# A change to a kernel

A Trainium2 kernel in raw Bass. Each change is traced through the code before it is run; then its result is given, and at the end why.

## The inputs

From the reference program:

~~~python
D_MODEL = 1024
BATCH = 1
SEQ = 256
DEPTH = 1
HEAD_DIM = 64
H_SB = 6
H_MOBA = 5
H_DSA = 5
W_SB = H_SB * HEAD_DIM
W_MOBA = H_MOBA * HEAD_DIM
W_DSA = H_DSA * HEAD_DIM
MOBA_BLOCK = 256
MOBA_TOPK = 3
MOBA_Q_CHUNK = 64
DSA_TOPK_MAX = 256
IDX_HEADS = 8
IDX_DIM = 64
Q_BLOCK = 128
D_FF = -(-8 * D_MODEL // (3 * 256)) * 256
N_BRANCH = 3
D_IN = 3 * W_SB + 3 * W_MOBA + 3 * W_DSA + IDX_HEADS * IDX_DIM + IDX_DIM + IDX_HEADS + N_BRANCH * D_MODEL
RMS_EPS = 1e-6
NEG_BIG = -1e30
ALIBI_HEADS = H_MOBA + H_DSA
kernel_name = "hybrid_sb_moba_dsa_adaln_sandwich"
_drawn_inputs = setup_inputs
def setup_inputs(seed: int = 0) -> dict:
    key = jax.random.key(seed)
    ks = jax.random.split(key, 16)
    nrm = lambda k, shape, s: jax.random.normal(k, shape, jnp.float32) * s
    L, D = DEPTH, D_MODEL
    return {
        "x": nrm(ks[0], (BATCH, SEQ, D), 1.0),
        "c": nrm(ks[1], (BATCH, D), 1.0),
        "w_ada": nrm(ks[2], (L, D, 6 * D), 0.5 * D ** -0.5),
        "b_ada": nrm(ks[3], (L, 6 * D), 0.01),
        "g_pre_mix": 1.0 + nrm(ks[4], (L, D), 0.02),
        "g_post_mix": 1.0 + nrm(ks[5], (L, D), 0.02),
        "w_in": nrm(ks[6], (L, D, D_IN), D ** -0.5),
        "b_gate": nrm(ks[7], (L, N_BRANCH * D), 0.01),
        "w_proj_sb": nrm(ks[8], (L, W_SB, D), W_SB ** -0.5),
        "w_proj_moba": nrm(ks[9], (L, W_MOBA, D), W_MOBA ** -0.5),
        "w_proj_dsa": nrm(ks[10], (L, W_DSA, D), W_DSA ** -0.5),
        "w_o": nrm(ks[11], (L, D, D), D ** -0.5),
        "g_pre_ffn": 1.0 + nrm(ks[12], (L, D), 0.02),
        "g_post_ffn": 1.0 + nrm(ks[13], (L, D), 0.02),
        "w_up": nrm(ks[14], (L, D, 2 * D_FF), D ** -0.5),
        "w_down": nrm(ks[15], (L, D_FF, D), D_FF ** -0.5),
    }
def setup_inputs(seed=0):
    import zlib
    import numpy as np
    out = dict(_drawn_inputs(seed))
    spreads = {}
    factors = {'b_ada': 2.875,
     'g_pre_mix': 2.873,
     'g_post_mix': 8.0,
     'b_gate': 21.505,
     'g_pre_ffn': 22.579,
     'g_post_ffn': 33.176}
    for name, (base, spread) in spreads.items():
        noise = np.random.default_rng([zlib.crc32(name.encode()), seed]).standard_normal(out[name].shape)
        drawn = base * np.exp(spread * noise) if base else spread * noise
        out[name] = __import__('jax').numpy.asarray(drawn.astype(out[name].dtype))
    for name, factor in factors.items():
        out[name] = (out[name] * factor).astype(out[name].dtype)
    return out
~~~

## The kernel

This version passes the check below. Parts that the changes do not touch are left out, as marked.

~~~python
from contextlib import ExitStack
import concourse.bass as bass
from concourse import mybir
F32 = mybir.dt.float32
F32R = mybir.dt.float32r
ALU = mybir.AluOpType
ACT = mybir.ActivationFunctionType
AX_X = mybir.AxisListType.X
P = 128
D = 1024
KC = D // P
S = 256
TT = S // P
HD = 64
H_SB, H_MB, H_DS, H_IX = 6, 5, 5, 8
# ... lines 16 to 19 left out
SCALE = HD ** -0.5
MASKED = -1e30
TAKEN = -3e38
LOWEST = -3.4e38
SLOPES = [2.0 ** (-8.0 * (i + 1) / (H_MB + H_DS)) for i in range(H_MB + H_DS)]
CAUSAL = 3 * P
BANK = 512
sizes = [W_SB] * 3 + [W_MB] * 3 + [W_DS] * 3 + [W_IX, HD, H_IX, 3 * D]
offs = [sum(sizes[:i]) for i in range(len(sizes))]
# ... lines 29 to 38 stand in the diff
N_PROJ = D // PROJ_COLS
B_PROJ = N_MIX
B_WO = B_PROJ + N_PROJ
B_FFN = B_WO + 2
FSTEP = 2 * P
N_FFN = FF // FSTEP
FIRST_BLOCK, FIRST_UNIT = 4, 10
# ... lines 46 to 48 left out
PORTION = [0, 3, 6, KC]
# ... lines 50 to 56 left out
def mix_units():
    units = []
    def features(b, tile, cols, base=0):
        for n, c in enumerate(range(0, cols, P)):
            units.append((b, "features", base + c, min(P, cols - c), tile + n))
    def tokens(b, what, base, cols, dest):
        for t in range(TT):
            units.append((b, what, base, cols, (t, dest)))
    def keys(b, tq, tk, cols):
        features(b, tk, cols - HD)
        units.append((b, "last head", cols - HD, P, (tk + cols // P, tq + cols // P)))
    units.append((0, "index keys and weights", 0, HD + H_IX, T_KIX))
    features(1, T_QIX, W_IX)
    features(2, T_QMB, W_MB - HD)
    heads = [(T_QMB + h // 2, HD * (h % 2)) for h in range(H_MB)] + [(T_KMB + h // 2, HD * (h % 2)) for h in range(H_MB)]
    for n in range(H_MB - 1, 2 * H_MB, 2):
        units.append((3, "two heads", HD * (n - H_MB), P, (heads[n], heads[n + 1])))
    tokens(4, "values", 0, W_MB, V_MB)
    features(5, T_QSB, W_SB)
    features(6, T_KSB, W_SB)
    tokens(7, "values", 0, W_SB, V_SB)
    features(8, T_QDS, W_DS - HD)
# ... lines 79 to 89 stand in the diff
BLOCK_DONE = UNITS_DONE + PROJ_DONE + WO_DONE
def y_done(t, n):
    return PROJ_DONE[-1] + 3 * t + 2 + n
O_CHUNK = {"mb": [3, 3, 4, 4, 7], "sb": [0, 0, 1, 1, 2, 2], "ds": [5, 5, 6, 6, 8]}
N_OCH = 9
FULL_OCH = 7
BRANCH_CHUNKS = {"sb": [0, 1, 2], "mb": [3, 4, 7], "ds": [5, 6, 8]}
HEADS = [("mb", h, T_QMB, T_KMB, V_MB) for h in range(H_MB)]
HEADS += [("sb", h, T_QSB, T_KSB, V_SB) for h in range(H_SB)]
HEADS += [("ds", h, T_QDS, T_KDS, V_DS) for h in range(H_DS)]
N_HEADS = len(HEADS)
HEAD_START = 14
HEAD_EVERY = 2
SCORES_AT = {HEAD_START + HEAD_EVERY * n: n for n in range(N_HEADS)}
EXP_AT = {u + 1: n for u, n in SCORES_AT.items()}
NORM_AT = {u + 2: n for u, n in SCORES_AT.items()}
SECOND_AT = {u + 3: n for u, n in SCORES_AT.items()}
PAIRS = [(n, n + 1) for n in range(N_HEADS - 1) if HEADS[n][0] == HEADS[n + 1][0] and HEADS[n][1] % 2 == 0]
OUTPUT_AT = {}
# ... lines 109 to 118 left out
SOFT_NO = {n: i for i, n in enumerate(n for n in range(N_HEADS) if HEADS[n][0] != "sb")}
SB_FIRST = H_MB
SB_NO = {n: i for i, n in enumerate(n for n in range(N_HEADS) if HEADS[n][0] == "sb")}
def z_place(n):
    branch, h = HEADS[n][0:2]
    if branch == "mb":
        return 2 + n % 2
    if branch == "sb":
        return 2 + h % 4
    return (5, 4, 2, 3, 2)[h]
Z_BEFORE = {n: max([m for m in range(n) if z_place(m) == z_place(n)], default=None) for n in range(N_HEADS)}
def softs_before(n):
    return sum(1 for m in SOFT_NO if m < n)
# ... lines 132 to 158 left out
VEC_GATE, VEC_ADA, VEC_PRE_MIX, VEC_POST_MIX, VEC_PRE_FFN, VEC_POST_FFN, VEC_END = (
    0, 3 * KC, 9 * KC, 10 * KC, 11 * KC, 12 * KC, 13 * KC)
SIGMOID_FROM = max(EXP_AT) + 1
# ... lines 162 to 175 left out
def decoder_layer(nc, x, c, w_ada, b_ada, g_pre_mix, g_post_mix, w_in, b_gate, w_proj_sb,
                  w_proj_moba, w_proj_dsa, w_o, g_pre_ffn, g_post_ffn, w_up, w_down, out):
    ctx = ExitStack()
    with ctx:
        def sb(name, shape, dt=F32, scope=ctx):
            return scope.enter_context(nc.sbuf_tensor(name, shape, dt))
        def sem(name):
            return ctx.enter_context(nc.semaphore(name))
        raw = [sb(f"raw{i}", [P, KC * BANK]) for i in range(2)]
        whi = [sb(f"whi{i}", [P, KC * BANK], F32R) for i in range(2)]
        wlo = [sb(f"wlo{i}", [P, KC * BANK], F32R) for i in range(2)]
# ... lines 187 to 206 left out
        qscale = sb("qscale", [P, 6])
        mix = ExitStack()
        v = sb("v", [P, TT, D], scope=mix)
        qk = sb("qk", [P, 3 * KC, S], scope=mix)
# ... lines 211 to 228 left out
        bufp = [sb(f"bufp{i}", [P, CAUSAL], scope=mix) for i in range(2)]
        buft = [sb(f"buft{i}", [P, CAUSAL], scope=mix) for i in range(2)]
        squares0 = [acc[:, D * t:D * (t + 1)] for t in range(TT)]
        htmp, rootrow = [b[:, 0:S] for b in bufp], buft[0][:, 0:S]
        smax = sb("smax", [P, 2, TT], scope=mix)
        ssum = sb("ssum", [P, 2, TT], scope=mix)
        mix.close()
        early = ExitStack()
        sb("early_pad", [P, (TT + 3 * KC // 4 + N_OCH // 4) * D + (N_OCH % 4 + FULL_OCH) * S], scope=early)
        wo_early = sb("wo_early", [P, 2, D], F32R, scope=early)
        wo_last = sb("wo_last", [P, 2, D], F32R, scope=early)
        early.close()
        gated_part = ExitStack()
        sb("prod_pad", [P, TT * D + (3 * KC + N_OCH + FULL_OCH) * S + 2 * D + BANK + 4 * CAUSAL + 4 * P + 2 * TT * 8 + VEC_END],
# ... lines 243 to 248 stand in the diff
        sp_cut = [[sb(f"sp_{name}{i}", [P, CAUSAL], F32R, scope=cut_part) for i in range(2)] for name in ("hi", "lo")]
        cut_part.close()
        start = ExitStack()
        ada = sb("ada", [P, KC, 2, ADA_COLS], scope=start)
        end_hi, end_lo = [[sb(f"end_{name}{i}", [P, CHUNK_COLS], F32R, scope=start) for i in range(2)] for name in ("hi", "lo")]
        start.close()
        ffn = ExitStack()
        gb = [None] + [sb(f"gb{g}", [P, D], scope=ffn) for g in (1, 2)]
        draw = [sb(f"draw{i}", [P, 2, D], scope=ffn) for i in range(2)]
        dhi = [sb(f"dhi{i}", [P, 2, D], F32R, scope=ffn) for i in range(2)]
        dlo = [sb(f"dlo{i}", [P, 2, D], F32R, scope=ffn) for i in range(2)]
# ... lines 260 to 265 left out
        bank = [psum[:, i, :] for i in range(8)]
        B_UNIT, B_Z, B_T, B_O, B_ADA = 0, 2, 4, 6, 7
        B_Y = ((6, 0), (4, 6))
        B_TURNED = (2, 4)
        B_UP = ((2, 3), (0, 1))
# ... lines 271 to 279 left out
        part_in = [sem(f"part_in{i}") for i in range(2)]
        raw_in = [sem(f"raw_in{i}") for i in range(2)]
        down_in = [sem(f"down_in{i}") for i in range(2)]
        x_in, c_in, stored = [sem(f"x_in{t}") for t in range(TT)], sem("c_in"), sem("stored")
        consts, qscale_set = sem("consts"), sem("qscale_set")
# ... lines 285 to 290 stand in the diff
        m_ready, m_turned = sem("m_ready"), sem("m_turned")
        c_ready = sem("c_ready")
        act_step, dve_step = sem("act_step"), sem("dve_step")
        ss_ready, var_ready, sqrt_ready, xn_ready = sem("ss_ready"), sem("var_ready"), sem("sqrt_ready"), sem("xn_ready")
        x_turned, h_act, h_dve, h_hi, h_lo = sem("x_turned"), sem("h_act"), sem("h_dve"), sem("h_hi"), sem("h_lo")
# ... lines 296 to 304 left out
        z_ready, max_ready, exp_ready, p_ready = sem("z_ready"), sem("max_ready"), sem("exp_ready"), sem("p_ready")
# ... lines 306 to 328 left out
        def chunk_view(bufs, ends, k):
            if k >= 6 and ends is not None:
                return ends[k - 6][:, :]
            if k >= 6:
                k -= 3
            return bufs[k // 3][:, CHUNK_COLS * (k % 3):CHUNK_COLS * (k % 3 + 1)]
        def first_place(u):
            return bank[u // 2][:, S * (u % 2):S * (u % 2 + 1)]
        def mod_columns(first, n):
# ... lines 338 to 343 stand in the diff
                return buf[:, 0:KC * n].rearrange("p (k n) -> p k n", n=n)
            if b < B_WO:
                return buf[:, 0:N_OCH * PROJ_COLS].rearrange("p (k n) -> p k n", n=PROJ_COLS)
            if b < B_FFN:
                return buf[:, :].rearrange("p (k n) -> p k n", n=D)
            return buf[:, :].rearrange("p (k n) -> p k n", n=BANK)
        def block_parts(b):
            every = slice(None)
            if b == 1:
                return [(P, every, slice(P * q, P * (q + 1))) for q in range(4)]
            if b < N_MIX or b >= B_FFN:
                return [(P, slice(2 * q, 2 * q + 2), every) for q in range(4)]
            if b < B_WO:
                return [(P, slice(0, 3), every), (P, slice(3, 5), every), (P, slice(5, FULL_OCH), every),
# ... lines 358 to 376 left out
        def _(sp):
# ... lines 378 to 380 left out
            def load_ada(g):
                c0, c1 = P * PORTION[g], P * PORTION[g + 1]
                for p in range(KC // 2):
                    if g:
                        sp.wait_ge(gemv, (KC // 2) * (g - 1) + p + 1)
                    for a in range(2):
                        sp.dma_start(ada[:, 2 * p:2 * p + 2, a, 0:c1 - c0],
                                     ada_dram[:, 2 * p:2 * p + 2, D * a + c0:D * a + c1]).then_inc(ada_in[p], 16)
# ... lines 389 to 397 left out
            def load(b):
                dst, arrived = raw[b % 2], raw_in[b % 2]
# ... lines 400 to 413 left out
                elif b < B_WO:
                    c0 = PROJ_COLS * (b - B_PROJ)
                    view = block_view(dst, b)
                    cols = slice(c0, c0 + PROJ_COLS)
# ... lines 418 to 465 left out
            for t in range(TT):
                for n in range(2):
                    cols = slice(BANK * n, BANK * (n + 1))
# ... lines 469 to 472 left out
        def _(pool):
# ... lines 474 to 537 left out
            pool.dma_start(gsum[0:1, :], b_ada[0:1, 5 * D:6 * D]).then_inc(gate_bias_in, 16)
            for k in range(KC):
                pool.wait_ge(gate_done, k + 1)
                pool.dma_start(gpart, ada_dram[:, k, 5 * D:6 * D]).then_inc(gate_in, 16)
        @block.scalar
        def _(act):
            steps = [0]
            def then(ins):
                steps[0] += 1
                ins.then_inc(act_step, 1)
                act.wait_ge(act_step, steps[0])
            def cut_hi(b, q):
                if q == 0:
# ... lines 551 to 553 left out
                    else:
                        act.wait_ge(units, hold(b))
                p, chunks, cols = block_parts(b)[q]
                act.activation(block_view(whi[b % 2], b)[0:p, chunks, cols], block_view(raw[b % 2], b)[0:p, chunks, cols],
                               ACT.Copy).then_inc(w_hi, 1)
            def cut_wo_hi(k):
                act.wait_ge(wo_in[k], 16)
                if k == 3:
                    act.wait_ge(units, hold(B_PROJ))
                elif k == 7:
                    act.wait_ge(m_turned, 2)
                elif k < 4:
                    act.wait_ge(units, hold(B_WO))
                elif k == 6:
                    act.wait_ge(units, hold(B_WO + 1))
                act.activation(wo_hi(k), wo_raw(k), ACT.Copy).then_inc(wo_hi_done, 1)
            def square_sum(j, n, src, squares):
                act.activation(squares, src, ACT.Square, accum_out=ssq[:, j, n:n + 1]).then_inc(ss_ready, 1)
            def root(j):
                act.wait_ge(var_ready, j + 1)
                act.activation(root_[:, j:j + 1], var[:, j:j + 1], ACT.Sqrt).then_inc(sqrt_ready, 1)
                act.activation(minus_half[:, j:j + 1], var[:, j:j + 1], ACT.Copy, scale=-0.5).then_inc(half_ready, 1)
            def load_roots():
                act.activation(warm[:, :], csil[:, 0:1], ACT.Sqrt, scale=0.0, bias=1.0)
            def modulate(t):
                act.wait_ge(x_turned, 2 * t + 1)
                act.wait_ge(col_ready, 3)
                for c in range(4):
                    act.activation(hx[:, t, c, :], bank[B_TURNED[t]][:, P * c:P * (c + 1)], ACT.Identity,
                                   bias=col[1][:, 8 + c:9 + c], scale=col[2][:, c:c + 1]).then_inc(h_act, 1)
            def cut_h(t):
                tokens = slice(P * t, P * (t + 1))
                for half, ready in enumerate((h_act, h_dve)):
                    act.wait_ge(ready, 4 * (t + 1))
                    act.activation(hhi[:, 4 * half:4 * half + 4, tokens], hx[:, t, 4 * half:4 * half + 4, :],
                                   ACT.Copy).then_inc(h_hi, 1)
            def keep_gain(g):
                act.wait_ge(gain_turned, g)
# ... lines 592 to 618 stand in the diff
                    if u == FIRST_GATE:
                        act.wait_ge(vec_ready, 1)
                    ins = act.activation(gates[:, dest, :], src[:, 0:S], ACT.Sigmoid if u >= SIGMOID_FROM else ACT.Identity,
                                         bias=vecs[:, VEC_GATE + dest:VEC_GATE + dest + 1])
                ins.then_inc(unit_read, 1)
# ... lines 624 to 635 left out
            act.activation(root_[:, 0:TT], var[:, 0:TT], ACT.Sqrt).then_inc(sqrt_ready, 2)
            for i in (0, 2):
                act.wait_ge(x_raw_turned, i + 1)
                act.activation(h32[:, 2 * i:2 * i + 2, :], turned_two(i), ACT.Copy).then_inc(x_kept_act, 1)
            def keep_row(g, c0, c1):
# ... lines 641 to 643 left out
                act.activation(mrow[:, P * c0:P * c1], bank[5][:, P * c0:P * c1], ACT.Copy).then_inc(row_kept, 1)
            def chunk_cut_hi(k, front):
                act.wait_ge((front_in if front else back_in)[k], 16)
                cols = front_cols(front)
                act.activation(chunk_view(whi, end_hi, k)[:, cols], chunk_view(raw, None, k)[:, cols], ACT.Copy).then_inc(w_hi, 1)
            def chunk_h_hi(k):
                act.wait_ge(mod_cols, columns_made(k))
                act.wait_ge(x_scaled, k + 1)
                act.activation(hhi[:, k, :], h32[:, k, :], ACT.Identity, bias=col[0][:, k:k + 1],
                               scale=col[0][:, KC + k:KC + k + 1]).then_inc(chunk_hi, 1)
            for k in range(KC):
# ... lines 655 to 665 left out
                else:
                    act.wait_ge(front_in[k], 16)
                    act.wait_ge(back_in[k], 16)
                    act.activation(chunk_view(whi, end_hi, k), chunk_view(raw, None, k), ACT.Copy).then_inc(w_hi, 2)
                    chunk_h_hi(k)
                if k == 2:
                    act.wait_ge(consts, 2)
                    act.activation(ones[:, :], neg1[:, :], ACT.Copy, scale=-1.0).then_inc(ones_set, 1)
                    act.activation(neg_all[:, :], neg1[:, :], ACT.Copy).then_inc(ones_set, 1)
# ... lines 675 to 680 left out
            for u in range(FIRST_UNIT, N_UNITS):
# ... lines 682 to 685 left out
                if u in EXP_AT and EXP_AT[u] in SB_NO:
                    n = EXP_AT[u]
                    act.wait_ge(z_ready, n + 1)
                    if SB_NO[n] == 0:
                        act.wait_ge(p_turned, softs_before(n))
                    z = bank[z_place(n)][:, 0:CAUSAL]
                    e = bufa[n % 2][:, :]
                    if n >= 2:
                        act.wait_ge(sums if n - 2 in SB_NO else p_ready, (SB_NO[n - 2] + 1) if n - 2 in SB_NO else SOFT_NO[n - 2] + 1)
                    then(act.activation(e, z, ACT.Abs))
                    then(act.activation(e, e, ACT.Exp, scale=-1.0))
                    act.activation(e, e, ACT.Ln, bias=1.0).then_inc(ln_ready, 1)
                take_unit(u)
                if u in NORM_AT and NORM_AT[u] in SB_NO:
                    n = NORM_AT[u]
                    act.wait_ge(sp_masked, 2 * (SB_NO[n] + 1))
                    act.activation(sp_cut[0][n % 2][:, :], bufp[n % 2][:, :], ACT.Copy).then_inc(sp_hi, 1)
                if u in LOGIT_PAIR_AT:
                    for h in (2 * LOGIT_PAIR_AT[u], 2 * LOGIT_PAIR_AT[u] + 1):
                        act.wait_ge(logits, h + 1)
                        if h >= 2:
                            act.wait_ge(score_added, TT * (h - 1))
                        act.activation(bufp[h % 2][:, :], bank[B_Z + h % 4][:, 0:CAUSAL], ACT.Relu).then_inc(relu_ready, 1)
                if u in EXP_AT and EXP_AT[u] in SOFT_NO:
                    n = EXP_AT[u]
                    branch, h = HEADS[n][0:2]
                    act.wait_ge(max_ready, SOFT_NO[n] + 1)
                    if n >= 2:
                        if n - 2 in SB_NO:
                            act.wait_ge(sums, SB_NO[n - 2] + 1)
                        else:
                            act.wait_ge(p_turned, SOFT_NO[n - 2] + 1)
                    for t, (c0, c1) in enumerate(((0, P), (P, CAUSAL))):
                        ins = act.activation(bufp[n % 2][:, c0:c1], bufa[n % 2][:, c0:c1], ACT.Exp,
                                             scale=SLOPES[2 * h + (branch == "ds")],
                                             bias=smax[:, n % 2, t:t + 1], accum_out=ssum[:, n % 2, t:t + 1])
                    ins.then_inc(exp_ready, 1)
                if u in OUTPUT_AT:
                    heads = OUTPUT_AT[u]
# ... lines 725 to 730 stand in the diff
                        act.wait_ge(o_ready, n - 1)
                    if n in SB_NO:
                        act.wait_ge(sums, SB_NO[n] + 1)
                        act.activation(buft[n % 2][:, :], bank[z_place(n)][:, 0:CAUSAL], ACT.Exp).then_inc(a_ready, 1)
                    else:
                        act.wait_ge(p_turned, SOFT_NO[n] + 1)
                        act.activation(buft[n % 2][:, :], bank[B_T][:, 0:CAUSAL], ACT.Copy).then_inc(pt_ready, 1)
                if u in GAIN_AT:
                    keep_gain(GAIN_AT[u])
                if SIGMOID_FROM <= u < SIGMOID_FROM + SIGMOID_BATCHES:
                    i = u - SIGMOID_FROM
                    if i == 0:
                        act.wait_ge(unit_read, SIGMOID_FROM)
                    tiles = slice(EARLY_GATES * i // SIGMOID_BATCHES, EARLY_GATES * (i + 1) // SIGMOID_BATCHES)
                    act.activation(gates[:, tiles, :], gates[:, tiles, :], ACT.Sigmoid).then_inc(sig_ready, 1)
            def merge_hi(f):
                act.wait_ge(merged, f + 1)
                act.wait_ge(units, N_UNITS)
                act.activation(hhi[:, f, :], h32[:, f, :], ACT.Copy).then_inc(m_hi, 1)
# ... lines 750 to 759 left out
            def second_up_hi(q):
                if q == 0:
                    act.wait_ge(raw_in[0], RAW_COUNT[0] + 32)
                    act.wait_ge(units, BLOCK_DONE[B_WO])
                act.activation(block_view(whi[1], B_FFN)[:, 2 * q:2 * q + 2, :],
                               block_view(raw[0], B_FFN)[:, 2 * q:2 * q + 2, :], ACT.Copy).then_inc(up_hi, 1)
            def cut_up_hi(i, part, q):
                if q == 0:
                    act.wait_ge(raw_in[part], RAW_COUNT[part] + 16 * (i + 2 - part))
                    act.wait_ge(up_done, 4 * (i - 1))
                act.activation(block_view(whi[part], B_FFN)[:, 2 * q:2 * q + 2, :],
                               block_view(raw[part], B_FFN)[:, 2 * q:2 * q + 2, :], ACT.Copy).then_inc(up_hi, 1)
            def cut_down_hi(i, slot, first=False):
# ... lines 773 to 775 left out
                act.activation(dhi[slot][:, :, :], draw[slot][:, :, :], ACT.Copy).then_inc(d_hi, 1)
            def norm_y(k, t):
                j = 2 + 2 * t if k == 0 else 6 + t
                for n in range(2):
                    if k == 0:
                        act.wait_ge(units, y_done(t, n))
# ... lines 782 to 810 left out
            def silu_tile(i, slot, j, whole):
                if whole:
                    act.wait_ge(up_done, 2 * (j + 1))
                    src = bank[j][:, 0:S]
                else:
                    act.wait_ge(gate_summed, 2 * (i - 1) + j + 1)
                    src = fsil[slot][:, j, :]
# ... lines 818 to 850 left out
        def _(dve):
            steps = [0]
            def then(ins):
                steps[0] += 1
                ins.then_inc(dve_step, 1)
                dve.wait_ge(dve_step, steps[0])
            def cut_lo(b, q):
                dve.wait_ge(w_hi, 4 * b + q + 1)
                p, chunks, cols = block_parts(b)[q]
# ... lines 860 to 894 left out
            def columns(g):
# ... lines 896 to 901 left out
                if g == 1:
                    ins = dve.tensor_tensor(first, first, vecs[:, VEC_POST_MIX:VEC_POST_MIX + KC], ALU.mult)
                else:
                    ins = dve.scalar_tensor_tensor(first, first, 1.0, vecs[:, VEC_PRE_FFN:VEC_PRE_FFN + KC], ALU.add, ALU.mult)
                then(ins)
                dve.sem_inc(col_ready, 1)
            def accumulate(n):
                g, k, a = ADA_PARTS[n]
                sums, part = acc[:, D * a:D * (a + 1)], ada_part[n % 2]
# ... lines 911 to 915 left out
                if k == 0:
                    ins = dve.tensor_scalar(sums, part, csil[:, 0:1], None, ALU.mult)
                else:
                    ins = dve.scalar_tensor_tensor(sums, part, csil[:, k:k + 1], sums, ALU.mult, ALU.add)
                ins.then_inc(acc_done, 1)
            def rows(g):
                dve.wait_ge(summed, g)
                dve.tensor_copy(mrow[:, :], bank[B_ADA][:, :]).then_inc(m_ready, 1)
            for i, (h, ds) in enumerate((h, ds) for ds in (0, 1) for h in (0, 2, 4)):
                for odd in range(2 if h < 4 else 1):
                    ins = dve.memset(qscale[HD * odd:HD * (odd + 1), i:i + 1], SCALE / SLOPES[2 * (h + odd) + ds])
# ... lines 927 to 956 left out
            def scale_x(c0, c1):
                i = c0 // 2
                dve.wait_ge(x_kept_dve if i % 2 else x_kept_act, i // 2 + 1)
                dve.tensor_tensor(h32[:, c0:c1, :], h32[:, c0:c1, :], rootrow[:, None, :].to_broadcast([P, c1 - c0, S]),
                                  ALU.mult).then_inc(x_scaled, c1 - c0)
# ... lines 962 to 965 left out
            def chunk_cut_lo(k, front):
                dve.wait_ge(w_hi, 2 * k + (1 if front else 2))
                cols = front_cols(front)
                dve.tensor_tensor(chunk_view(wlo, end_lo, k)[:, cols], chunk_view(raw, None, k)[:, cols],
                                  chunk_view(whi, end_hi, k)[:, cols].bitcast(F32), ALU.subtract).then_inc(w_lo, 1)
            def first_columns(k):
                dve.wait_ge(mod_first, portion_of(k) + 1)
                sums, base = mod_columns(True, 1), VEC_ADA + KC + k
                dve.tensor_scalar(col[0][:, KC + k:KC + k + 1], sums[:, 1, :], vecs[:, VEC_PRE_MIX + k:VEC_PRE_MIX + k + 1],
                                  vecs[:, base:base + 1], ALU.mult, ALU.add).then_inc(mod_cols, 1)
                dve.tensor_tensor(col[0][:, k:k + 1], sums[:, 0, :], vecs[:, VEC_ADA + k:VEC_ADA + k + 1], ALU.add).then_inc(mod_cols, 1)
            def other_columns(c0, c1):
                dve.wait_ge(mod_turned, portion_of(c0) + 1)
                n, sums = c1 - c0, mod_columns(False, c1 - c0)
                scale, base = col[0][:, KC + c0:KC + c1], VEC_ADA + KC + c0
                then(dve.tensor_tensor(scale, sums[:, 1, :], vecs[:, VEC_PRE_MIX + c0:VEC_PRE_MIX + c1], ALU.mult))
                dve.tensor_tensor(scale, scale, vecs[:, base:base + n], ALU.add).then_inc(mod_cols, 1)
                dve.tensor_tensor(col[0][:, c0:c1], sums[:, 0, :], vecs[:, VEC_ADA + c0:VEC_ADA + c1], ALU.add).then_inc(mod_cols, 1)
            def chunk_h(k):
# ... lines 985 to 988 left out
                dve.tensor_scalar(htmp[k % 2], h32[:, k, :], col[0][:, KC + k:KC + k + 1], col[0][:, k:k + 1],
                                  ALU.mult, ALU.add).then_inc(tmp_ready, 1)
            def chunk_rest(k):
                dve.wait_ge(tmp_ready, k + 1)
                dve.wait_ge(chunk_hi, k + 1)
                dve.tensor_tensor(hlo[:, k, :], htmp[k % 2], hhi[:, k, :].bitcast(F32), ALU.subtract).then_inc(chunk_lo, 1)
            for k in range(KC):
# ... lines 996 to 1003 left out
                else:
                    dve.wait_ge(w_hi, 2 * k + 2)
                    dve.tensor_tensor(chunk_view(wlo, end_lo, k), chunk_view(raw, None, k),
                                      chunk_view(whi, end_hi, k).bitcast(F32), ALU.subtract).then_inc(w_lo, 2)
                    chunk_rest(k)
# ... lines 1009 to 1017 stand in the diff
                    cut_wo_lo(k)
                if u == FIRST_UNIT:
                    dve.wait_ge(wix_turned, 1)
                    then(dve.tensor_copy(wix[:, :, :], bank[B_ADA][:, 0:TT * H_IX].rearrange("p (t h) -> p t h", t=TT)))
                    dve.sem_inc(wix_ready, 1)
                if u in LOGIT_PAIR_AT:
                    for h in (2 * LOGIT_PAIR_AT[u], 2 * LOGIT_PAIR_AT[u] + 1):
                        dve.wait_ge(relu_ready, h + 1)
                        if h:
                            dve.wait_ge(score_added, TT * h)
                        for t, (c0, c1) in enumerate(((0, P), (P, CAUSAL))):
                            w = wix[:, t, h:h + 1]
                            if h == 0:
                                ins = dve.tensor_scalar(score[:, c0:c1], bufp[0][:, c0:c1], w, 0.0, ALU.mult, ALU.add)
                            else:
                                ins = dve.scalar_tensor_tensor(score[:, c0:c1], bufp[h % 2][:, c0:c1], w, score[:, c0:c1],
                                                               ALU.mult, ALU.add)
                            ins.then_inc(score_added, 1)
                if u in OUTPUT_AT:
                    heads = OUTPUT_AT[u]
                    parts, ch = HD * len(heads), O_CHUNK[HEADS[heads[0]][0]][HEADS[heads[0]][1]]
                    dve.wait_ge(o_hi, heads[-1] + 1)
                    lo = olo[0:parts, ch, :] if ch < FULL_OCH else ohi[HD:P, ch, :]
                    dve.tensor_tensor(lo, bank[B_O][0:parts, 0:S], ohi[0:parts, ch, :].bitcast(F32),
                                      ALU.subtract).then_inc(o_lo, len(heads))
                if u in NORM_AT and NORM_AT[u] in SOFT_NO:
# ... lines 1044 to 1053 stand in the diff
                    dve.tensor_tensor(sp_cut[1][n % 2][:, :], bufp[n % 2][:, :], sp_cut[0][n % 2][:, :].bitcast(F32),
                                      ALU.subtract).then_inc(sp_lo, 1)
                if u in EXP_AT and EXP_AT[u] in SB_NO:
                    n = EXP_AT[u]
                    z = bank[z_place(n)][:, 0:CAUSAL]
                    i = SB_NO[n]
                    dve.wait_ge(ln_ready, i + 1)
                    if n >= 2:
                        if n - 2 in SB_NO:
                            dve.wait_ge(sums, SB_NO[n - 2] + 1)
                        else:
                            dve.wait_ge(p_turned, SOFT_NO[n - 2] + 1)
                    dve.scalar_tensor_tensor(bufp[n % 2][:, :], z, 0.0, bufa[n % 2][:, :], ALU.max, ALU.add).then_inc(sp_ready, 1)
                if u in SCORES_AT and SCORES_AT[u] in SOFT_NO:
# ... lines 1068 to 1072 left out
                    dve.wait_ge(z_ready, n + 1)
                    if n - 2 in SB_NO:
                        dve.wait_ge(sums, SB_NO[n - 2] + 1)
                    if n == 0:
                        dve.wait_ge(consts, 8)
                    for t, (c0, c1) in enumerate(((0, P), (P, CAUSAL))):
                        ins = dve.tensor_tensor_reduce(bufa[n % 2][:, c0:c1], z[:, c0:c1], reach(n)[:, c0:c1], 1.0, LOWEST,
                                                       ALU.add, ALU.max, smax[:, n % 2, t:t + 1])
                    then(ins)
                    dve.tensor_scalar(smax[:, n % 2, :], smax[:, n % 2, :], -slope, None, ALU.mult).then_inc(max_ready, 1)
                if u in ROUND_AT:
                    r = ROUND_AT[u]
                    src = score if r == 0 else work
# ... lines 1086 to 1088 left out
                    for t, c0, c1 in halves:
                        ins = dve.max(top8[:, t, :], src[:, c0:c1])
                    then(ins)
                    for t, c0, c1 in halves:
                        ins = dve.match_replace(work[:, c0:c1], top8[:, t, :], src[:, c0:c1], TAKEN)
# ... lines 1094 to 1105 left out
            def gate_tile(f):
                if f == 0:
                    dve.wait_ge(sig_ready, SIGMOID_BATCHES)
                    dve.wait_ge(unit_read, N_UNITS)
# ... lines 1110 to 1123 left out
            p, chunks, cols = block_parts(B_PROJ + 1)[3]
# ... lines 1125 to 1153 left out
            def add_residual(k, t):
                j = 2 + 2 * t if k == 0 else 6 + t
                halves = [slice(BANK * n, BANK * (n + 1)) for n in range(2)]
                def gain(n):
                    dve.wait_ge(ss_ready, 2 * j + n + 1)
                    ins = dve.tensor_tensor(xn[:, t, halves[n]], bank[B_Y[k][t] + n][:, :], gb[k + 1][:, halves[n]], ALU.mult)
# ... lines 1160 to 1243 left out
            for n in range(2):
                cols = slice(BANK * n, BANK * (n + 1))
# ... lines 1246 to 1249 left out
        def _(pe):
# ... lines 1251 to 1254 left out
            def row_products(g, p):
# ... lines 1256 to 1262 left out
                for odd in range(2):
                    for a in range(2):
                        p0 = 64 * odd + 32 * a
# ... lines 1266 to 1292 left out
            def first_unit(u, k, passes=(0, 1, 2)):
                b, what, c0, n, dest = UNITS[u]
# ... lines 1295 to 1320 left out
            def turn_x(t):
                for half, ready in enumerate((xn_ready, xn_other)):
                    pe.wait_ge(ready, t + 1)
                    for c in range(4 * half, 4 * half + 4):
                        dst = bank[B_TURNED[t] + half][:, P * (c % 4):P * (c % 4 + 1)]
                        mm = pe.transpose(dst, xn[:, t, P * c:P * (c + 1)], ident[:, :])
                    mm.then_inc(x_turned, 1)
            def unit(u):
                b, what, c0, n, dest = UNITS[u]
                if u < FIRST_UNIT + 2:
# ... lines 1331 to 1336 stand in the diff
                        pe.wait_ge(w_hi, 4 * b + k // 2 + 1)
                        pe.wait_ge(w_lo, 4 * b + k // 2 + 1)
                    if what != "values":
                        mm = three(bank[B_UNIT + u % 2][0:n, 0:S], [x[:, k, :] for x in w], [hhi[:, k, :], hlo[:, k, :]],
                                   k == 0, k == KC - 1)
                    else:
                        t = dest[0]
                        mm = three(bank[B_UNIT + u % 2][:, 0:n], [x[:, k, P * t:P * (t + 1)] for x in (hhi, hlo)],
                                   [x[:, k, :] for x in w], k == 0, k == KC - 1)
                mm.then_inc(units, 1)
            def query_major(heads, done):
                for dst, q, k, p0 in heads:
# ... lines 1349 to 1360 stand in the diff
                    if m is None:
                        pe.wait_ge(relu_ready, H_IX)
                    elif m in SB_NO:
                        pe.wait_ge(a_ready, SB_NO[m] + 1)
                    else:
                        pe.wait_ge(max_ready, SOFT_NO[m] + 1)
                    if z_place(n) == B_T:
                        pe.wait_ge(pt_ready, softs_before(SB_FIRST))
# ... lines 1369 to 1376 stand in the diff
                    pe.wait_ge(sp_lo, i + 1)
                    if i == 0:
                        pe.wait_ge(ones_set, 2)
                    z = bank[z_place(n)]
                    for s in (sp_cut[0][n % 2], sp_cut[1][n % 2]):
                        pe.matmul(z[:, 0:CAUSAL], tri[:, :], s[:, :], start=False, stop=False, skip_group_check=True)
                        mm = pe.matmul(z[:, P:S], neg_all[:, :], s[:, S:CAUSAL], start=False, stop=True, skip_group_check=True)
                    mm.then_inc(sums, 1)
                else:
                    i = SOFT_NO[n]
                    pe.wait_ge(p_ready, i + 1)
                    if i >= 1:
                        pe.wait_ge(pt_ready, i)
                    for m in range(n + 2):
                        if m < N_HEADS and z_place(m) == B_T and HEADS[m][0] == "ds":
                            pe.wait_ge(max_ready, SOFT_NO[m] + 1)
# ... lines 1393 to 1395 left out
            def output(heads):
                for n in heads:
                    if n in SB_NO:
                        pe.wait_ge(a_masked, 2 * (SB_NO[n] + 1))
                    else:
                        pe.wait_ge(pt_ready, SOFT_NO[n] + 1)
                if heads[0]:
                    pe.wait_ge(o_lo, heads[0])
                for keys in range(2):
                    for n in heads:
                        h, v0 = HEADS[n][1], HEADS[n][4]
                        p0, a = HD * (h % 2), buft[n % 2]
                        dst, cols = bank[B_O][p0:p0 + HD, :], slice(v0 + HD * h, v0 + HD * (h + 1))
                        if keys == 0:
                            pe.matmul(dst[:, 0:S], v[:, 0, cols], a[:, 0:S], start=True, stop=False, skip_group_check=True)
                        else:
                            pe.matmul(dst[:, P:S], v[:, 1, cols], a[:, S:CAUSAL], start=False, stop=True,
                                      skip_group_check=True).then_inc(o_ready, 1)
# ... lines 1414 to 1461 left out
            for k in range(KC):
# ... lines 1463 to 1469 left out
                for u in range(FIRST_UNIT):
                    mm = first_unit(u, k)
                    if k == KC - 1:
                        mm.then_inc(units, 1)
# ... lines 1474 to 1480 left out
            for u in range(FIRST_UNIT, N_UNITS):
                unit(u)
                if u == FIRST_UNIT:
                    pe.wait_ge(col_ready, 1)
                    for t in range(TT):
# ... lines 1486 to 1490 left out
                if u in TURN_AT:
                    turn_rows(TURN_AT[u])
                if u in GAIN_AT:
                    turn_gain(GAIN_AT[u])
                if u in LOGIT_PAIR_AT:
# ... lines 1496 to 1503 stand in the diff
                                 for h in (2 * j, 2 * j + 1)], logits)
                if u in OUTPUT_AT:
                    output(OUTPUT_AT[u])
                if u in SECOND_AT:
                    second(SECOND_AT[u])
                if u in TOGETHER_AT:
                    scores(TOGETHER_AT[u])
            for f in range(KC):
# ... lines 1512 to 1521 left out
                for i, branch in enumerate(("sb", "mb", "ds")):
                    dst = branches(f)[:, S * i:S * (i + 1)]
# ... lines 1524 to 1529 left out
                mm.then_inc(units, 1)
            def out_part(t, half, n, kk):
                k, cols = 4 * half + kk, slice(BANK * n, BANK * (n + 1))
# ... lines 1533 to 1538 left out
            for t in range(TT):
                if t == 1:
                    pe.wait_ge(unit_read, N_UNITS)
# ... lines 1542 to 1546 left out
                mm.then_inc(units, 1)
                for n in range(2):
# ... lines 1549 to 1552 left out
                    mm.then_inc(units, 1)
# ... lines 1554 to 1581 left out
            def up(i, slot, first):
# ... lines 1583 to 1585 left out
                for j in range(2):
# ... lines 1587 to 1590 left out
                    for a in range(2):
# ... lines 1592 to 1596 left out
                        dst = bank[B_UP[j][a]]
# ... lines 1598 to 1621 left out
            def gate_rows():
# ... lines 1623 to 1627 left out
                for n in range(2):
                    cols = slice(BANK * n, BANK * (n + 1))
# ... lines 1630 to 1652 left out
def kernel(**inputs):
# ... lines 1654 to 1659 left out
    for name in _INS:
        a = _np.ascontiguousarray(inputs[name])
        arrays[f"in_{name}_dram"] = a
        args.append(nc.dram_tensor(f"in_{name}_dram", a.shape, _mybir.dt.from_np(a.dtype), kind="ExternalInput").ap())
    for i, (shape, dtype) in enumerate(_OUTS):
        dt = _mybir.dt.from_np(_np.dtype(dtype))
        args.append(nc.dram_tensor(f"out_{i}_dram", shape, dt, kind="ExternalOutput").ap())
# ... lines 1667 to 1669 left out
~~~

## The check

Each version is built for the chip and then run in the instruction-level simulator with its race detector on. The run must end, and the outputs must be finite and agree with the reference within bounds. A version can fail by a data race, a semaphore race, a deadlock, NaN or inf, wrong values, a read of memory that it has not written, or a refusal by the build. The simulator fills memory that was never written with NaN and refuses most reads of bytes that still belong to an earlier tile.

## Change 1, to the kernel above

~~~diff
--- before.py
+++ after.py
@@ -29,10 +29,11 @@
 (O_QSB, O_KSB, O_VSB, O_QMB, O_KMB, O_VMB, O_QDS, O_KDS, O_VDS, O_QIX, O_KIX, O_WIX, O_GATE) = offs
 T_QIX, T_KIX, T_QMB, T_KMB, T_QSB, T_KSB, T_QDS, T_KDS = 0, 4, 5, 8, 11, 14, 17, 20
 V_MB, V_SB, V_DS = 0, W_MB, W_MB + W_SB
-GATE_BLOCKS = 3 * D // BANK
+GATE_COLS = 3 * P
+GATE_BLOCKS = 3 * D // GATE_COLS
 MIX_BLOCKS = [(O_KIX, HD + H_IX), (O_QIX, W_IX), (O_QMB, W_MB - HD), (O_KMB - HD, HD + W_MB), (O_VMB, W_MB),
               (O_QSB, W_SB), (O_KSB, W_SB), (O_VSB, W_SB), (O_QDS, W_DS - HD), (O_KDS - HD, HD + W_DS), (O_VDS, W_DS)]
-MIX_BLOCKS += [(O_GATE + BANK * i, BANK) for i in range(GATE_BLOCKS)]
+MIX_BLOCKS += [(O_GATE + GATE_COLS * i, GATE_COLS) for i in range(GATE_BLOCKS)]
 KEY_BLOCKS = (3, 9)
 N_MIX = len(MIX_BLOCKS)
 PROJ_COLS = 256
@@ -79,11 +80,17 @@
     keys(9, T_QDS, T_KDS, W_DS)
     tokens(10, "values", 0, W_DS, V_DS)
     for g in range(3 * D // P):
-        units.append((11 + g // 4, "gate", g % 4 * P, P, g))
+        units.append((11 + g * P // GATE_COLS, "gate", g * P % GATE_COLS, P, g))
     return units
 UNITS = mix_units()
 N_UNITS = len(UNITS)
 FIRST_GATE = N_UNITS - 3 * D // P
+LOW_UNITS = [n for n, u in enumerate(UNITS) if u[1] in ("two heads", "last head") or u[1] == "features" and u[4] >= T_QMB]
+LOW_TILES = [t + n for t in (T_QMB, T_KMB, T_QSB, T_KSB) for n in range(3)] + [T_QDS, T_QDS + 1, T_KDS, T_KDS + 1]
+LOW_SLOT = {t: i for i, t in enumerate(LOW_TILES)}
+LOW_SLOT.update({T_QDS + 2: LOW_SLOT[T_QMB], T_KDS + 2: LOW_SLOT[T_KMB]})
+def lows_until(u):
+    return sum(1 for n in LOW_UNITS if n <= u)
 UNITS_DONE = [max(n for n, u in enumerate(UNITS) if u[0] == b) + 1 for b in range(N_MIX)]
 PROJ_DONE = [N_UNITS + 2 * (i + 1) for i in range(N_PROJ)]
 WO_DONE = [PROJ_DONE[-1] + 4, PROJ_DONE[-1] + 6]
@@ -243,6 +250,10 @@
            scope=gated_part)
         prod = [sb(f"prod{i}", [P, 3, S], scope=gated_part) for i in range(2)]
         gated_part.close()
+        qk_part = ExitStack()
+        sb("qk_pad", [P, TT * D], scope=qk_part)
+        qk_hi = sb("qk_hi", [P, 3 * KC, S], F32R, scope=qk_part)
+        qk_part.close()
         cut_part = ExitStack()
         sb("cut_pad", [P, TT * D + (3 * KC + N_OCH + FULL_OCH) * S + 2 * D + BANK + 4 * CAUSAL + 4 * P + 2 * TT * 8 + VEC_END],
            scope=cut_part)
@@ -285,6 +296,7 @@
         w_hi, w_lo = sem("w_hi"), sem("w_lo")
         units = sem("units")
         unit_read = sem("unit_read")
+        unit_low, sum_inverse = sem("unit_low"), sem("sum_inverse")
         gemv = sem("gemv")
         acc_done = sem("acc_done")
         summed = sem("summed")
@@ -338,6 +350,23 @@
             return bank[7 if first else 6][:, 0:2 * n].rearrange("p (c a) -> p a c", a=2)
         def front_cols(front):
             return slice(0, Q_COLS) if front else slice(Q_COLS, CHUNK_COLS)
+        def qk_low(tile):
+            i = LOW_SLOT[tile]
+            return (whi + wlo)[i // 4][:, KC * GATE_COLS + S * (i % 4):KC * GATE_COLS + S * (i % 4 + 1)]
+        def unit_place(u):
+            return first_place(u) if u < FIRST_UNIT else bank[B_UNIT + u % 2]
+        def qk_parts(u):
+            b, what, c0, n, dest = UNITS[u]
+            if what == "two heads":
+                return [(tile, p0, HD * part, HD, SCALE / SLOPES[8] if tile == T_QMB + 2 else 1.0) for part, (tile, p0) in enumerate(dest)]
+            if what == "last head":
+                return [(tile, 0, HD * part, HD, SCALE / SLOPES[9] if tile == T_QDS + 2 else 1.0) for part, tile in enumerate(dest)]
+            scale = SCALE if T_QSB <= dest < T_KSB else 1.0
+            if T_QMB <= dest < T_KMB:
+                scale = qscale[0:n, dest - T_QMB:dest - T_QMB + 1]
+            elif T_QDS <= dest < T_KDS:
+                scale = qscale[0:n, 3 + dest - T_QDS:4 + dest - T_QDS]
+            return [(dest, 0, 0, n, scale)]
         def block_view(buf, b):
             if b < N_MIX:
                 n = MIX_BLOCKS[b][1]
@@ -592,27 +621,17 @@
                 act.activation(grow[g][:, :], bank[B_ADA][0:KC, 0:P], ACT.Copy).then_inc(grow_ready, 1)
             def take_unit(u):
                 b, what, c0, n, dest = UNITS[u]
-                src = first_place(u) if u < FIRST_UNIT else bank[B_UNIT + u % 2]
+                src = unit_place(u)
                 act.wait_ge(units, 2 * (u // 2) + 2 if u < FIRST_UNIT else u + 1)
                 if what == "index keys and weights":
                     act.activation(qk[0:HD, dest, :], src[0:HD, 0:S], ACT.Copy)
                     act.activation(qk[HD:2 * HD, dest, :], src[0:HD, 0:S], ACT.Copy)
                     ins = act.activation(wixt[HD:n, :], src[HD:n, 0:S], ACT.Copy)
+                elif u in LOW_UNITS:
+                    for tile, p0, s0, np, scale in qk_parts(u):
+                        ins = act.activation(qk_hi[p0:p0 + np, tile, :], src[s0:s0 + np, 0:S], ACT.Copy, scale=scale)
                 elif what == "features":
-                    scale = SCALE if T_QSB <= dest < T_KSB else 1.0
-                    if T_QMB <= dest < T_KMB:
-                        scale = qscale[0:n, dest - T_QMB:dest - T_QMB + 1]
-                    elif T_QDS <= dest < T_KDS:
-                        scale = qscale[0:n, 3 + dest - T_QDS:4 + dest - T_QDS]
-                    ins = act.activation(qk[0:n, dest, :], src[0:n, 0:S], ACT.Copy, scale=scale)
-                elif what == "two heads":
-                    for part, (tile, p0) in enumerate(dest):
-                        scale = SCALE / SLOPES[8] if tile == T_QMB + 2 else 1.0
-                        ins = act.activation(qk[p0:p0 + HD, tile, :], src[HD * part:HD * (part + 1), 0:S], ACT.Copy, scale=scale)
-                elif what == "last head":
-                    for part in range(2):
-                        scale = SCALE / SLOPES[9] if dest[part] == T_QDS + 2 else 1.0
-                        ins = act.activation(qk[0:HD, dest[part], :], src[HD * part:HD * (part + 1), 0:S], ACT.Copy, scale=scale)
+                    ins = act.activation(qk[0:n, dest, :], src[0:n, 0:S], ACT.Copy)
                 elif what == "values":
                     ins = act.activation(v[:, dest[0], dest[1]:dest[1] + n], src[:, 0:n], ACT.Copy)
                 else:
@@ -725,6 +744,12 @@
                     parts, ch = HD * len(heads), O_CHUNK[HEADS[heads[0]][0]][HEADS[heads[0]][1]]
                     act.wait_ge(o_ready, heads[-1] + 1)
                     act.activation(ohi[0:parts, ch, :], bank[B_O][0:parts, 0:S], ACT.Copy).then_inc(o_hi, len(heads))
+                if u in NORM_AT and NORM_AT[u] in SOFT_NO:
+                    n = NORM_AT[u]
+                    act.wait_ge(sum_inverse, SOFT_NO[n] + 1)
+                    for t, (c0, c1) in enumerate(((0, P), (P, CAUSAL))):
+                        ins = act.activation(bufp[n % 2][:, c0:c1], bufp[n % 2][:, c0:c1], ACT.Copy, scale=ssum[:, n % 2, t:t + 1])
+                    ins.then_inc(p_ready, 1)
                 if u in SECOND_AT:
                     n = SECOND_AT[u]
                     if n >= 2:
@@ -1009,9 +1034,18 @@
             dve.sem_inc(col_ready, 1)
             for q in range(4):
                 cut_lo(FIRST_BLOCK, q)
+            def take_low(u):
+                dve.wait_ge(unit_read, 2 * (u // 2) + 2 if u < FIRST_UNIT else u + 1)
+                src = unit_place(u)
+                for tile, p0, s0, np, scale in qk_parts(u):
+                    low, high = qk_low(tile)[p0:p0 + np, :], qk_hi[p0:p0 + np, tile, :].bitcast(F32)
+                    ins = dve.scalar_tensor_tensor(low, src[s0:s0 + np, 0:S], scale, high, ALU.mult, ALU.subtract)
+                ins.then_inc(unit_low, 1)
             def reach(n):
                 return dsel if HEADS[n][0] == "ds" else dist
             for u in range(FIRST_UNIT, N_UNITS):
+                for m in [m for m in LOW_UNITS if m == u - 1 or u == FIRST_UNIT and m < u]:
+                    take_low(m)
                 for b, q in PIECES_AT.get(u, []):
                     cut_lo(b, q)
                 for k in WO_AT.get(u, []):
@@ -1044,10 +1078,7 @@
                     n = NORM_AT[u]
                     i = SOFT_NO[n]
                     dve.wait_ge(exp_ready, i + 1)
-                    then(dve.reciprocal(ssum[:, n % 2, :], ssum[:, n % 2, :]))
-                    for t, (c0, c1) in enumerate(((0, P), (P, CAUSAL))):
-                        ins = dve.tensor_scalar(bufp[n % 2][:, c0:c1], bufp[n % 2][:, c0:c1], ssum[:, n % 2, t:t + 1], None, ALU.mult)
-                    ins.then_inc(p_ready, 1)
+                    dve.reciprocal(ssum[:, n % 2, :], ssum[:, n % 2, :]).then_inc(sum_inverse, 1)
                 if u in NORM_AT and NORM_AT[u] in SB_NO:
                     n = NORM_AT[u]
                     dve.wait_ge(sp_hi, SB_NO[n] + 1)
@@ -1331,6 +1362,8 @@
                     pe.wait_ge(unit_read, 2 * (u - FIRST_UNIT + 1))
                 else:
                     pe.wait_ge(unit_read, u - 1)
+                    if u - 2 in LOW_UNITS:
+                        pe.wait_ge(unit_low, lows_until(u - 2))
                 w = [block_view(x[b % 2], b)[:, :, c0:c0 + n] for x in (whi, wlo)]
                 for k in range(KC):
                     if k % 2 == 0 and UNITS[u - 1][0] != b:
@@ -1349,12 +1382,20 @@
                     pe.matmul(dst[:, 0:P], q[p0:p0 + HD, 0:P], k[p0:p0 + HD, 0:P], start=True, stop=True)
                 for dst, q, k, p0 in heads:
                     pe.matmul(dst[:, P:CAUSAL], q[p0:p0 + HD, P:S], k[p0:p0 + HD, :], start=True, stop=True).then_inc(done, 1)
-            def key_major(heads, done):
-                for dst, q, k, p0 in heads:
-                    pe.matmul(dst[:, 0:S], k[p0:p0 + HD, 0:P], q[p0:p0 + HD, :], start=True, stop=False, skip_group_check=True)
-                for dst, q, k, p0 in heads:
-                    pe.matmul(dst[:, S:CAUSAL], k[p0:p0 + HD, P:S], q[p0:p0 + HD, P:S], start=False, stop=True,
-                              skip_group_check=True).then_inc(done, 1)
+            def head_products(heads, cols, rows, fresh, done=None):
+                for i, (a, b) in enumerate(((0, 0), (0, 1), (1, 0))):
+                    for dst, left, right, p0 in heads:
+                        mm = pe.matmul(dst[:, cols], left[a][p0:p0 + HD, rows[0]], right[b][p0:p0 + HD, rows[1]], start=fresh and i == 0,
+                                       stop=i == 2, skip_group_check=True)
+                        if done is not None and i == 2:
+                            mm.then_inc(done, 1)
+            def query_major_cut(heads, done):
+                head_products(heads, slice(0, P), (slice(0, P), slice(0, P)), True)
+                head_products(heads, slice(P, CAUSAL), (slice(P, S), slice(0, S)), True, done)
+            def key_major_cut(heads, done):
+                heads = [(dst, k, q, p0) for dst, q, k, p0 in heads]
+                head_products(heads, slice(0, S), (slice(0, P), slice(0, S)), True)
+                head_products(heads, slice(S, CAUSAL), (slice(P, S), slice(P, S)), False, done)
             def scores(together):
                 for n in together:
                     m = Z_BEFORE[n]
@@ -1369,8 +1410,11 @@
                 made = []
                 for n in together:
                     _, h, tq, tk, _ = HEADS[n]
-                    made.append((bank[z_place(n)], qk[:, tq + h // 2, :], qk[:, tk + h // 2, :], HD * (h % 2)))
-                (key_major if together[0] in SB_NO else query_major)(made, z_ready)
+                    q, k = [(qk_hi[:, tile, :], qk_low(tile)) for tile in (tq + h // 2, tk + h // 2)]
+                    made.append((bank[z_place(n)], q, k, HD * (h % 2)))
+                pe.wait_ge(unit_low, max(lows_until(u) for u in LOW_UNITS for part in qk_parts(u)
+                                         if part[0] in [t + HEADS[n][1] // 2 for n in together for t in HEADS[n][2:4]]))
+                (key_major_cut if together[0] in SB_NO else query_major_cut)(made, z_ready)
             def second(n):
                 if n in SB_NO:
                     i = SB_NO[n]
@@ -1496,8 +1540,10 @@
                     j = LOGIT_PAIR_AT[u]
                     if j == 0:
                         pe.wait_ge(unit_read, 8)
+                        pe.wait_ge(unit_low, lows_until(7))
                     if j == 1:
                         pe.wait_ge(unit_read, 10)
+                        pe.wait_ge(unit_low, lows_until(9))
                     if j >= 2:
                         pe.wait_ge(relu_ready, 2 * (j - 1))
                     query_major([(bank[B_Z + h % 4], qk[:, T_QIX + h // 2, :], qk[:, T_KIX, :], HD * (h % 2))
~~~

### Trace

1. The hunks in order.
- `GATE_COLS = 3 * P`: gate blocks shrink from 512 to 384 columns, and `GATE_BLOCKS` goes from 6 to 8.
- `LOW_UNITS`, `LOW_TILES`, `LOW_SLOT`, `lows_until`: tables of units and 16 slots; the gate unit index follows `GATE_COLS`.
- `qk_hi`: an F32R name over `qk`'s place.
- Semaphores `unit_low` and `sum_inverse`.
- `qk_low` (tails of `whi`/`wlo`), `unit_place`, `qk_parts`.
- `take_unit`: low units write `qk_hi`.
- ACT gains the softmax normalisation; DVE keeps the reciprocal.
- DVE gains `take_low`.
- PE: `unit`, `scores` and the logits wait on `unit_low`; the scores become three products.

2. Block numbering. `MIX_BLOCKS` has 11 + 8 = 19 entries, formerly 17, so `B_PROJ` stays odd and projection blocks keep their buffer parity. Gate tile g=0 gives block 11, offset 0; g=11 gives 11 + 1408//384 = 14, offset 256; g=23 gives 11 + 2944//384 = 18, offset 256. Each lies in 384 columns. Units run 0; 1-4; 5,6; 7-9; 10,11; 12-14; 15-17; 18,19; 20,21; 22-24; 25,26; 27-50, so `N_UNITS` is 51. `PIECES_AT`, `hold` and `RAW_COUNT` are in left-out lines; two-unit blocks such as 4 and 7 already exist, so nothing printed requires four units per block.

3. Are the `qk_low` slots inside the buffers? A buffer has 8·512 = 4096 elements; slot 3 ends at 3072 + 1024 = 4096. `LOW_TILES` has 12 + 4 = 16 entries, four per buffer over four buffers. Exact fit.

4. Does a weight block cover a slot while it is live? Blocks 4 to 18 have at most 384 columns, hence 8·384 = 3072 elements, ending where slots begin. Block 1 has 512 columns, but blocks 0-3 are handled as chunks before `FIRST_UNIT`. With 72 + 512 + 256 + 384 = 1224 columns, three chunks reach 3672, over slots. DVE writes no slot until iteration 10, after `dve.wait_ge(unit_read, 2 * (u // 2) + 2 ...)`. For unit 5 that is 6, and ACT first waited `units` ≥ 6, incremented at k=7. By the Trainium skill's TensorE page, matmuls complete in program order, so chunks 0-5 have been read; 6 and 7 use `end_hi`/`end_lo`. Closed.

5. The other end: who overwrites slots later? Projection blocks use 9·256 = 2304 elements. Full-width blocks start at `B_WO`. The last head's score is at u = 14 + 30 = 44 at the latest unless `TOGETHER_AT` (not printed) moves it. `cut_wo_hi` waits on `hold(B_PROJ)` for k = 3 and on `hold(B_WO)` for k = 0 to 2; `hold` is left out, but if it is the completion of the block two before, the first is unit count 48, after the scores in PE order. `second_up_hi` waits `BLOCK_DONE[B_WO]`. No printed line overwrites a live slot.

6. Slot reuse: tiles 19 and 22 take the slots of tiles 5 and 8. Unit 24 fills them, in DVE iteration 25 after `unit_read` 25, hence after PE's unit 24. Tiles 5 and 8 serve heads 0 and 1, scored by iteration 16. PE completion order closes it.

7. `qk_hi` place. `qk_pad` is TT·D = 2048 columns, exactly `v`'s size, the first member of `mix`; 3·KC·S equals `qk`'s shape. It is the same bytes, so `ada`'s earlier use has the same ordering as before. Index tiles 0-4 remain under `qk` and are still read as `qk` by the logits. Every score tile (5 to 22) is filled through `qk_parts`. For "two heads", n=4 gives tile 7 and tile 8 low; n=6 gives tile 8 high and tile 9 low; n=8 gives tile 9 high and tile 10 low. Both halves are covered where the heads need them.

8. Operands of `take_low`. `scalar_tensor_tensor` takes one PSUM tensor, one SBUF tensor and a float or a `[n,1]` pointer scalar. For tile 8's upper half, PSUM starts at 0 and SBUF at 64. The two-SBUF quadrant hazard needs two SBUF tensor inputs in different quadrants; here there is one. Pointer scalars occur only for whole features starting at 0, with the SBUF tensor also at 0. The output is F32R, 4 bytes, in SBUF. `qscale` was memset by DVE; ACT reads it for the same unit before `unit_read`, so its existing ordering carries over.

9. Can DVE's PSUM reads collide? Units 5-9 sit in halves of banks 2, 3 and 4. The wait rounds up to both halves: unit 5 waits 6, units 6 and 7 wait 8, units 8 and 9 wait 10, so ACT has left the bank. PE reuses banks 2 and 3 for logits 0 and 1 after `unit_low` ≥ `lows_until(7)` = 3, and banks 4 and 5 after `lows_until(9)` = 5. Units 10 and 11 reuse banks 0 and 1, which held index units 0-3 only. Later, unit 14 rewrites bank 0 after unit 12: `unit_low` ≥ 6. Unit 26 waits for unit 24's count. Closed throughout.

10. Do `unit_low` counts come in time? DVE takes 5-9 in iteration 10 (9 is matched once in the list), then 12 in iteration 13, through 24 in iteration 25. PE unit(u) needs DVE to have finished iteration u−2; the printed DVE waits there concern, among others, `relu_ready`, `o_hi`, `exp_ready`, `sp_hi`, `ln_ready`, `z_ready`, `sums` and `p_turned`, fed by iterations up to u−2. Head 0 at u=14 needs units 5-8, head 11 at 36 needs at most unit 24. No cycle in printed lines.

11. Normalisation on ACT. DVE: `exp_ready`, reciprocal, `sum_inverse`. ACT then scales both parts of `bufp` by `ssum[:, n % 2, t:t + 1]` and raises `p_ready`. Is the same-engine read after exp ordered? The chain goes through `exp_ready` and `sum_inverse`, on the last exp of a FIFO engine. Is `ssum` overwritten early? Exp of n+2 waits `p_turned` when n is soft, which follows `p_ready`. In iteration u, DVE's needs before NORM (cuts, relu, `o_hi`) come from ACT code placed before its own NORM, and PE's `second` is an iteration later. No deadlock there.

12. Score products. For key-major, the first product over columns 0:256 has `start=True`; the other two add. Columns 256:384 have no start, but the bits were cleared by that start over the whole bank, so the first overwrites and two add. For query-major, the second region's `start=True` clears bits only after the first region's three products; the data stay. By the PSUM page that is sound. Paired heads use distinct banks (2/3, `2 + h % 4`, 5/4, 2/3). Each `z_ready` comes on the third product only. `second` adds with bits set. The swapped tuple in `key_major_cut` makes k stationary as before. Operands are both F32R, written as F32R by ACT and DVE; hi·hi + hi·lo + lo·hi omits only lo·lo, a tiny term.

13. Weighing. Riskiest is placing low parts in the tails of the weight buffers; `lows_until` waits, the 3072-element limit and unit 24's late reuse close it. Left-out `PIECES_AT`, `hold` and the builder's view of mixed start partitions leave some doubt. No fault was found, so the forecast is a pass.

Verdict before the run: it passes the check (chance of passing: 80 in 100).

### Result

The version passed the check. It also gave the right result on a Trainium2 chip.

## Why change 1 passed

A near version deadlocked:

~~~text
DeadlockException: Deadlock detected!
simulate(): machine quiescent with 7 timeline(s) still parked — deadlock:
  Core 0: ACT waits for DVE, DVE waits for ACT.
  The program has branches, so an instruction said to be still to come may never run.
  Core 0: ACT is stuck at I-645 (Activation, kernel.py:726): sum_inverse (Sem162) is 2 and must be >= 3. DVE I-1506 (Reciprocal, kernel.py:1081) would add 1, but comes 2 instructions after I-1503, where DVE is stuck; 7 more instructions would add to it.
[cut]
~~~

From that version to this one:

~~~diff
--- before.py
+++ after.py
@@ -720,10 +720,4 @@
                     act.wait_ge(sp_masked, 2 * (SB_NO[n] + 1))
                     act.activation(sp_cut[0][n % 2][:, :], bufp[n % 2][:, :], ACT.Copy).then_inc(sp_hi, 1)
-                if u in NORM_AT and NORM_AT[u] in SOFT_NO:
-                    n = NORM_AT[u]
-                    act.wait_ge(sum_inverse, SOFT_NO[n] + 1)
-                    for t, (c0, c1) in enumerate(((0, P), (P, CAUSAL))):
-                        ins = act.activation(bufp[n % 2][:, c0:c1], bufp[n % 2][:, c0:c1], ACT.Copy, scale=ssum[:, n % 2, t:t + 1])
-                    ins.then_inc(p_ready, 1)
                 if u in LOGIT_PAIR_AT:
                     for h in (2 * LOGIT_PAIR_AT[u], 2 * LOGIT_PAIR_AT[u] + 1):
@@ -751,4 +745,10 @@
                     act.wait_ge(o_ready, heads[-1] + 1)
                     act.activation(ohi[0:parts, ch, :], bank[B_O][0:parts, 0:S], ACT.Copy).then_inc(o_hi, len(heads))
+                if u in NORM_AT and NORM_AT[u] in SOFT_NO:
+                    n = NORM_AT[u]
+                    act.wait_ge(sum_inverse, SOFT_NO[n] + 1)
+                    for t, (c0, c1) in enumerate(((0, P), (P, CAUSAL))):
+                        ins = act.activation(bufp[n % 2][:, c0:c1], bufp[n % 2][:, c0:c1], ACT.Copy, scale=ssum[:, n % 2, t:t + 1])
+                    ins.then_inc(p_ready, 1)
                 if u in SECOND_AT:
                     n = SECOND_AT[u]
~~~

The place where it could most easily break is ACT's new normalisation, which waits in mid-iteration on DVE. DVE's iteration runs `dve.wait_ge(o_hi, heads[-1] + 1)` before `dve.reciprocal(ssum[:, n % 2, :], ssum[:, n % 2, :]).then_inc(sum_inverse, 1)`. ACT feeds that earlier wait with `then_inc(o_hi, len(heads))`. In this version ACT does so before `act.wait_ge(sum_inverse, SOFT_NO[n] + 1)`, so DVE can reach the reciprocal.

The near version put the normalisation ahead of the logit, softmax exponential and output blocks. ACT stopped with `sum_inverse` at 2, needing 3. That is `SOFT_NO` 2, head 2, iteration 14 + 4 + 2 = 20. DVE was stuck 2 instructions before the Reciprocal, on `o_hi`: the output subtraction stands just before it. The message does not name DVE's semaphore and `OUTPUT_AT` is not printed, but the other two semaphores that the move reorders had been raised: head 0's scores came only after `pe.wait_ge(relu_ready, H_IX)`, which is all 8 increments, and head 2's `exp_ready` comes from ACT's iteration 19. The "7 more" increments fit the ten softmax heads: 2 done, 1 blocked, 7 to come.

The rule comes from the code and the message: each engine follows its own program order, so two waits crossed between ACT and DVE never end.

The trace in hindsight. Step 11 decided it: "DVE's needs before NORM (cuts, relu, o_hi) come from ACT code placed before its own NORM" is exactly the order that the near version broke. 

Steps 2 and 5 leaned on left-out `PIECES_AT` and `hold`, steps 5 and 12 on `TOGETHER_AT`, and step 11's "cuts" on ACT lines not printed. The pass settles those doubts for the simulator: no weight write met a live low slot, and the build accepted the mixed start partitions. The chip run gave the right result as well. Step 13 ranked the slots in the weight buffers as riskiest; the near version's run shows the ACT order to be at least as fragile.

To carry over. When work moves from one engine to another with a new semaphore between them, list what the producing engine waits on earlier in the same iteration, and check that the consuming engine issues those increments before its new wait.
